# A change to a kernel

A Trainium2 kernel in Tile. Each change is traced through the code before it is run; then its result is given, and at the end why.

## The inputs

From the reference program:

~~~python
D_MODEL = 1024
BATCH = 1
SEQ = 256
DEPTH = 1
MEM_LEN = 256
HEAD_DIM = 64
MIX_WIDTH = D_MODEL
DA_WIDTH = MIX_WIDTH // 2
SB_WIDTH = MIX_WIDTH - DA_WIDTH
DA_HEADS = DA_WIDTH // (2 * HEAD_DIM)
DA_V = 2 * HEAD_DIM
SB_HEADS = SB_WIDTH // HEAD_DIM
DA_Q_COLS = DA_HEADS * 2 * HEAD_DIM
DA_K_COLS = DA_HEADS * 2 * HEAD_DIM
DA_V_COLS = DA_HEADS * DA_V
SB_COLS = SB_HEADS * HEAD_DIM
IN_COLS = DA_Q_COLS + DA_K_COLS + DA_V_COLS + 3 * SB_COLS
ROT_DIM = HEAD_DIM // 4
ROPE_THETA = 500000.0
X_HEADS = 4
X_HEAD_DIM = D_MODEL // X_HEADS
D_FF = 4 * D_MODEL
Q_BLOCK = 128
EPS = 1e-6
CHUNK = 64
MLA_HEADS = 8
MLA_Q_RANK = 384
MLA_KV_RANK = 256
MLA_NOPE = 64
MLA_ROPE = 32
MLA_V = 64
MLA_QK = MLA_NOPE + MLA_ROPE
ROPE_THETA_2 = 10000.0
RWKV_HEADS = 8
RWKV_HEAD = 64
RWKV_DIM = RWKV_HEADS * RWKV_HEAD
W_LORA = 64
A_LORA = 64
G_LORA = 128
LN_X_EPS = 64e-5
MIX_WIDTH_2 = MLA_HEADS * MLA_V + RWKV_DIM
MLA_COLS = MLA_Q_RANK + MLA_KV_RANK + MLA_ROPE
PEER_HEADS = 8
def setup_inputs(seed=0):
    out = dict(first_inputs(seed))
    for name, value in second_inputs(seed + 1).items():
        if name != "x":
            out[name + "_2"] = value
    return out
def setup_inputs(seed=0):
    import zlib
    import numpy as np
    out = dict(_drawn_inputs(seed))
    spreads = {}
    factors = {'g_subln': 2.806,
     'g_cross': 7.766,
     'g_mem': 6.357,
     'g_cq_2': 5.359,
     'g_qnorm_2': 5.255,
     'g_knorm_2': 5.545,
     'g_attn_out_2': 24.994,
     'ln_x_w_2': 51.645,
     'ln_x_b_2': 55.638,
     'g_ffn_2': 18.121,
     'r_k_2': 3.914}
    for name, (base, spread) in spreads.items():
        noise = np.random.default_rng([zlib.crc32(name.encode()), seed]).standard_normal(out[name].shape)
        drawn = base * np.exp(spread * noise) if base else spread * noise
        out[name] = __import__('jax').numpy.asarray(drawn.astype(out[name].dtype))
    for name, factor in factors.items():
        out[name] = (out[name] * factor).astype(out[name].dtype)
    return out
~~~

## The kernel

This version passes the check below. Parts that the changes do not touch are left out, as marked.

~~~python
import math
from contextlib import ExitStack
import numpy as np
import concourse.bass as bass
import concourse.tile as tile
from concourse import mybir
F32 = mybir.dt.float32
F32R = mybir.dt.float32r
BF = mybir.dt.bfloat16
F16 = mybir.dt.float16
I32 = mybir.dt.int32
U32 = mybir.dt.uint32
AF = mybir.ActivationFunctionType
OP = mybir.AluOpType
AX = mybir.AxisListType
PSUM = bass.MemoryType.PSUM
P = 128
T = 256
D = 1024
KC = D // P
EPS = 1e-6
NEG = -1e30
GS = 2.0 ** 15
LN_SET = "natural_log_exp_and_others"
RAW_BUFS = 3
HI_BUFS = 3
LO_BUFS = 2
U_FIRST = 40
ATT_BUFS = 2
LIN_PS = 4
POOL_ALL = 44
POOL_MOD = 3
AHEAD_A = 2
AHEAD_X = 2
AHEAD_O = 1
MLA_STEPS = 1
LIGHT = False
MLA_PRIO = 500
def _cols(v, width=None):
    v = np.asarray(v).reshape(-1)
    if v.size % P:
        v = np.concatenate([v, np.zeros(P - v.size % P, v.dtype)])
    return np.ascontiguousarray(v.reshape(-1, P).T)
def _stat(w):
    k, n = w.shape
    return np.ascontiguousarray(
        w.reshape(k // P, P, n // P, P).transpose(2, 1, 0, 3).reshape(n // P, P, k))
def _mov(w):
    k, n = w.shape
    return np.ascontiguousarray(
        w.reshape(k // 256, 2, P, n // 512, 512).transpose(3, 0, 2, 1, 4).reshape(n // 512, k // 256, P, 1024))
def _actT(x):
    t, d = x.shape
    return np.ascontiguousarray(x.T.reshape(d // P, P, t).transpose(1, 0, 2))
PV_LAYOUT = {}
def _pv(inputs):
    g = lambda n: np.asarray(inputs[n]).reshape(-1)
    rot = np.arange(96)
    rot[64:80], rot[80:96] = np.arange(80, 96), np.arange(64, 80)
    items = [("g_mix", g("g_mix")), ("g_cross", g("g_cross")), ("g_mem", g("g_mem")), ("g_mlp", g("g_mlp")),
# ... lines 61 to 63 left out
             ("k_k", g("k_k_2")), ("k_a", g("k_a_2")), ("r_k", g("r_k_2")), ("ln_w", g("ln_x_w_2")),
             ("ln_b", g("ln_x_b_2")), ("g_qn", g("g_qnorm_2")), ("g_kn", g("g_knorm_2")),
             ("g_qnr", g("g_qnorm_2")[rot]), ("g_knr", g("g_knorm_2")[rot])]
    cols, at = [], 0
    for n, v in items:
        c = _cols(v)
        PV_LAYOUT[n] = (at, at + c.shape[1])
        at += c.shape[1]
        cols.append(c)
    return np.ascontiguousarray(np.concatenate(cols, axis=1))
CL = {}
# ... lines 75 to 97 left out
    same = i[:, None] // 64 == i[None, :] // 64
# ... lines 99 to 106 left out
    f2 = np.float32(10000.0) ** (-np.arange(16, dtype=f) / f(16))
# ... lines 108 to 113 left out
    at, cols = 0, []
# ... lines 115 to 119 left out
def prep(inputs):
    I = {k: np.asarray(v) for k, v in inputs.items()}
    A = {}
# ... lines 123 to 164 left out
def body(tc, A, out, dbg=None, upto=99):
    nc = tc.nc
    dbg = dbg or {}
    V, S, G, PE = nc.vector, nc.scalar, nc.gpsimd, nc.tensor
    es = ExitStack()
    with es:
        const = es.enter_context(tc.tile_pool(name="const", bufs=1))
        wp = es.enter_context(tc.tile_pool(name="wp", bufs=1))
        psw = es.enter_context(tc.tile_pool(name="ps", bufs=1, space=PSUM))
        keep = es.enter_context(tc.tile_pool(name="keep", bufs=1))
        cnt = [0]
        def nm(s):
            cnt[0] += 1
            return f"{s}_{cnt[0]}"
        def plin():
            return psw.tile([P, 512], F32, tag="lin", name=nm("lin"), bufs=LIN_PS)
        def pw():
            return psw.tile([P, 512], F32, tag="w", name=nm("w"), bufs=8 - LIN_PS)
        def dump(name, ap):
            if name in dbg:
                nc.sync.dma_start(dbg[name], ap)
        tc.keep_in_program_order(S.preload_act_table_set(LN_SET))
        pv = const.tile(list(A["pv"].shape), F32, name="pv")
        nc.sync.dma_start(pv, A["pv"])
        xt = keep.tile([P, KC, T], F32, name="h")
        for j in range(4):
            nc.sync.dma_start(xt[:, 2 * j:2 * j + 2], A["xT"][:, 2 * j:2 * j + 2])
        def load(src, n=1024):
            raw = wp.tile([P, 1024], F32, tag="raw", name=nm("raw"), bufs=RAW_BUFS)
            nc.sync.dma_start(raw[:, :n], src)
            return raw
        ahead = [load(A["w_in_s"][0])]
        x0p = es.enter_context(tc.tile_pool(name="x0p", bufs=1))
        x2s = ExitStack()
        es.callback(x2s.close)
        x2p = x2s.enter_context(tc.tile_pool(name="x2p", bufs=1, side="right"))
        pre = ExitStack()
        es.callback(pre.close)
        early = pre.enter_context(tc.tile_pool(name="early", bufs=1))
        x1s = ExitStack()
        es.callback(x1s.close)
        x1p = x1s.enter_context(tc.tile_pool(name="x1p", bufs=1))
        xpools = (x0p, x1p, x2p)
        skv = ExitStack()
        kvp = skv.enter_context(tc.tile_pool(name="xkv", bufs=1))
        s1 = ExitStack()
        st = s1.enter_context(tc.tile_pool(name="st1", bufs=1))
        basic = const.tile([P, 2 * P], F32, name="basic")
        cst1 = st.tile([P, 6 * P], F32, name="cst1")
        cst = early.tile([P, CL["inv"][0] - 8 * P], F32, name="cst")
        nc.sync.dma_start(basic, A["consts"][:, :2 * P])
        pi = st.tile([P, 2, T], I32, name="posi")
        for j in range(2):
            nc.sync.dma_start(pi[:, j], bass.AP(tensor=A["pos"].tensor, offset=A["pos"].offset + j * T, ap=[[0, P], [1, T]]))
        inv = const.tile([P, 2], F32, name="inv")
# ... lines 220 to 223 left out
        lv = st.tile([P, 256], F32, name="lv")
        nc.sync.dma_start(lv, bass.AP(tensor=A["lam"].tensor, offset=A["lam"].offset, ap=[[0, P], [1, 256]]))
        nc.sync.dma_start(cst, A["consts"][:, 8 * P:CL["inv"][0]])
        def C(n):
            a, b = CL[n]
            for o, w, t_ in ((0, 2 * P, basic), (2 * P, 6 * P, cst1)):
                if o <= a < o + w:
                    return t_[:, a - o:b - o]
            return cst[:, a - 8 * P:b - 8 * P]
        def pvc(n, j=0):
            a, _ = PV_LAYOUT[n]
            return pv[:, a + j:a + j + 1]
        ident, ones, bones = C("ident"), C("ones"), C("bones")
        bias = const.tile([P, 5], F32, name="bias")
        EPSC, EPSX, LN20, HALFPI, NEPS = (bias[:, i:i + 1] for i in range(5))
        EPSB = {EPS: EPSC, 64e-5: EPSX}
# ... lines 240 to 244 left out
        identb = early.tile([P, P], BF, name="identb")
        mb1 = st.tile([P, 2, 2, P], BF, name="maskb1")
        mbc = early.tile([P, 2, P], BF, name="maskbc")
        def masks():
            G.tensor_copy(identb, ident)
            for dst, n in ((mb1[:, 0], "caus"), (mb1[:, 1], "strictT"), (mbc, "chunkm")):
                for j in range(2):
                    G.tensor_copy(dst[:, j], C(n))
        def split(raw, n=1024, eng=V):
            hi = wp.tile([P, 1024], F32R, tag="hi", name=nm("hi"), bufs=HI_BUFS)
            S.activation(hi[:, :n], raw[:, :n], AF.Copy)
            lo = wp.tile([P, 1024], F32R, tag="lo", name=nm("lo"), bufs=LO_BUFS)
            eng.tensor_tensor(lo[:, :n], raw[:, :n], hi.bitcast(F32)[:, :n], op=OP.subtract)
            return hi, lo
        def slab(src, n=1024, eng=V):
            return split(load(src, n), n, eng)
        def mm3(ps, lh, ll, rh, rl, start, stop):
            PE.matmul(ps, lhsT=lh, rhs=rh, start=start, stop=False)
            PE.matmul(ps, lhsT=lh, rhs=rl, start=False, stop=False)
            PE.matmul(ps, lhsT=ll, rhs=rh, start=False, stop=stop)
        def act_split(dst, src, j, scale=None):
            hi, lo = dst
            if scale is None:
                S.activation(hi[:, j], src, AF.Copy)
                V.tensor_tensor(lo[:, j], src, hi.bitcast(F32)[:, j], op=OP.subtract)
            else:
                S.activation(hi[:, j], src, AF.Identity, scale=scale)
                V.scalar_tensor_tensor(lo[:, j], src, scale, hi.bitcast(F32)[:, j], op0=OP.mult, op1=OP.subtract)
        class Blocks:
            def __init__(self, tiles):
                self.tiles = tiles
            def __getitem__(self, i):
                return self.tiles[i[1] // 2][(i[0], i[1] % 2) + i[2:]]
            def bitcast(self, dt):
                return Blocks([t_ and t_.bitcast(dt) for t_ in self.tiles])
        def x0(name, p, i, dt=F32R):
            return x0p.tile([P, 2, T], dt, tag=f"x0{p}{i}", name=nm(name + p))
        def xpair(name, slot):
            if slot == 0:
                return tuple(Blocks([x0(name, p, i) for i in range(4)]) for p in "hl")
            return tuple(xpools[slot].tile([P, KC, T], F32R, tag=f"x{slot}{p}", name=nm(name + p)) for p in "hl")
        def xslot(name, slot, shape):
            return [xpools[slot].tile([P] + shape, F32, tag=f"x{slot}{p}", name=nm(name + p)) for p in "hl"]
        def pair(pool, k, name, n=T):
            return (pool.tile([P, k, n], F32R, name=nm(name + "h")), pool.tile([P, k, n], F32R, name=nm(name + "l")))
        def lin_part(ps, x, w, k, nb, c0, c1):
            if ahead:
                wh, wl = split(ahead.pop(0))
            else:
                wh, wl = slab(w[nb][:, c0 * P:c1 * P], (c1 - c0) * P)
            for c in range(c0, c1):
                o = (c - c0) * P
                mm3(ps[:, :T], wh[:, o:o + P], wl[:, o:o + P], x[0][:, c], x[1][:, c], c == 0, c == k - 1)
        def lin_T(x, w, k, nbs, evac):
            for nb in nbs:
                ps = plin()
                for c in range(0, k, 8):
                    lin_part(ps, x, w, k, nb, c, min(k, c + 8))
                evac(nb, ps[:, :T])
        class Lin2:
            def __init__(self, x, w, evac, nbs=range(8), cut=4):
                self.a, self.evac, self.nbs, self.cut, self.ps = (x, w, KC), evac, list(nbs), cut, {}
            def ahead(self, n):
                for nb in self.nbs[len(self.ps):len(self.ps) + n]:
                    self.ps[nb] = plin()
                    lin_part(self.ps[nb], *self.a, nb, 0, self.cut)
            def finish(self):
                for nb in self.nbs:
                    if nb in self.ps:
                        lin_part(self.ps[nb], *self.a, nb, self.cut, KC)
                        self.evac(nb, self.ps[nb][:, :T])
                    else:
                        lin_T(*self.a, [nb], self.evac)
# ... lines 318 to 331 left out
        def tok3(ps, xh, xl, wh, wl, start, stop):
            PE.matmul(ps, lhsT=xh, rhs=wh, start=start, stop=False)
            PE.matmul(ps, lhsT=xh, rhs=wl, start=False, stop=False)
            PE.matmul(ps, lhsT=xl, rhs=wh, start=False, stop=stop)
        def rsq(dst, ss, n, eps=EPS, newton=None, tag="n", light=False, am=None):
            S.activation(dst, ss, AF.Ln, scale=1.0 / n, bias=EPSB[eps][:dst.shape[0]] if eps else 0.0)
            ins = S.activation(dst, dst, AF.Exp, scale=-0.5)
            if newton is not None or am is not None:
                if am is None:
                    am = newton.tile(list(dst.shape), F32, tag=tag + "a", name=nm("am"), bufs=1)
                if light:
                    S.activation(am, ss, AF.Identity, scale=-0.5 / n, bias=NEPS[:dst.shape[0]])
                else:
                    V.tensor_scalar(am, ss, -0.5 / n, -0.5 * eps, op0=OP.mult, op1=OP.add)
                for _ in range(2):
                    (G if light else V).tensor_tensor(am, am, dst, op=OP.mult)
                V.scalar_tensor_tensor(dst, am, 1.5, dst, op0=OP.add, op1=OP.mult)
            return ins
        def sumsq(pool, src, j, k, ps, mat=None, scale=None, bufs=2):
            q = pool.tile([P, T], F32, tag="sq" if bufs == 2 else "sq0", name=nm("sq"), bufs=bufs)
            if scale is None:
                S.activation(q, src, AF.Square)
            else:
                S.activation(q, src, AF.Square, scale=scale)
            PE.matmul(ps[:, :T], lhsT=ones if mat is None else mat, rhs=q, start=j == 0, stop=j == k - 1)
        class SumSq:
            def __init__(self, pool, k, tag=""):
                self.pool, self.k, self.n = pool, k, 0
                self.acc = pool.tile([P, T], F32, tag="sqa" + tag, name=nm("sqa"), bufs=1) if k > 1 else None
            def add(self, src, scale=None):
                last = self.n == self.k - 1
                q = self.acc if self.n == 0 and not last else self.pool.tile([P, T], F32, tag="sq", name=nm("sq"), bufs=2)
                if scale is None:
                    S.activation(q, src, AF.Square)
                else:
                    S.activation(q, src, AF.Square, scale=scale)
                if 0 < self.n and not last:
                    G.tensor_tensor(self.acc, self.acc, q, op=OP.add)
                self.n += 1
                self.q = q
            def ps(self):
                p_ = pw()
                if self.acc is not None:
                    PE.matmul(p_[:, :T], lhsT=ones, rhs=self.acc, start=True, stop=False)
                PE.matmul(p_[:, :T], lhsT=ones, rhs=self.q, start=self.acc is None, stop=True)
                return p_
        def rcol(dst, r):
            ps = pw()
            for t in range(2):
                PE.matmul(ps[:, t:t + 1], lhsT=r[0:1, t * P:t * P + P], rhs=ones[0:1, 0:1], start=t == 0, stop=t == 1,
                          skip_group_check=True)
            V.tensor_copy(dst, ps[:, 0:2])
        def trig(eng, j, dst_c, dst_s):
            INV2PI = 1.0 / (2 * math.pi)
            MAGIC = 1.5 * 2 ** 23
            PI = 3.1415925
            c1, c2 = 6.28125, 0.0019340515136718750
            c3 = 2 * math.pi - c1 - c2
            if eng is V:
                ang, kf, r = (st.tile([P, T], F32, tag=n, name=nm("trig"), bufs=2) for n in ("qraw", "t1", "t2"))
            else:
                ang, kf, r, t_ = (st.tile([P, T], F32, name=nm("trig")) for _ in range(4))
# ... lines 394 to 408 left out
        def sines(tabs_):
            S.activation(tabs_[:, 1], tabs_[:, 1], AF.Sin)
            S.activation(tabs_[:, 0], tabs_[:, 0], AF.Sin, bias=HALFPI)
        tabs = early.tile([P, 4, T], F32, name="tabs")
        tabs1 = st.tile([P, 2, T], F32, name="tabs1")
        mc = st.tile([P, 2, T], F32, name="mc")
# ... lines 415 to 419 left out
        rb = st.tile([P, T], F32, name="rb")
# ... lines 421 to 428 left out
        rc = st.tile([P, 2], F32, name="rc")
        rcol(rc, rb)
        rC = st.tile([P, T], F32, name="rC")
        rS = st.tile([P, T], F32, name="rS")
        V.tensor_tensor(rC, rb, tabs1[:, 0], op=OP.mult)
        V.tensor_tensor(rS, rb, tabs1[:, 1], op=OP.mult)
        qk = st.tile([P, 16, T], F32, name="qk")
        vv = st.tile([P, 2, 2, 512], F32, name="vv")
        rb8 = st.tile([P, T], F32, name="rb8")
        V.tensor_scalar(rb8, rb, 0.125, None, op0=OP.mult)
        def ev1(nb, ps):
            if nb < 8:
                raw = st.tile([P, T], F32, tag="qraw", name=nm("qraw"), bufs=2)
# ... lines 442 to 444 left out
                t1 = st.tile([P, T], F32, tag="t1", name=nm("t1"), bufs=2)
                t2 = st.tile([P, T], F32, tag="t2", name=nm("t2"), bufs=2)
# ... lines 447 to 451 left out
        def ev1v(n, t, ps):
            S.activation(vv[:, n, t], ps, AF.Copy, scale=rc[:, t:t + 1])
# ... lines 454 to 458 left out
        lamt = early.tile([P, 4], F32, name="lamt")
        lp = st.tile([P, 2, 64], F32, name="lp")
# ... lines 461 to 470 left out
        dump("lam", lamt)
        def emit_y(pool, yp, j, src, r0=0, r1=P):
            S.activation(yp[0][r0:r1, j], src[r0:r1], AF.Copy)
            V.tensor_tensor(yp[1][r0:r1, j], src[r0:r1], yp[0].bitcast(F32)[r0:r1, j], op=OP.subtract)
        ms = xpair("ms", 2)
        kT = kvp.tile([P, KC, T], F32, name="xkT")
        xv = kvp.tile([P, 2, D], F32, name="xv")
        mts = ExitStack()
        mtp = mts.enter_context(tc.tile_pool(name="memt", bufs=1))
        mt = mtp.tile([P, KC, T], F32, name="memT")
# ... lines 481 to 486 left out
        rm = kvp.tile([P, T], F32, name="rm")
        rsq(rm, ssp[:, :T], D, newton=kvp)
        rmc = kvp.tile([P, 2], F32, name="rmc")
        rcol(rmc, rm)
        mts.close()
        gsub = early.tile([P, 1], F32, name="gsub")
        V.tensor_scalar(gsub, pvc("g_subln"), 0.8, None, op0=OP.mult)
        s2 = ExitStack()
        at = s2.enter_context(tc.tile_pool(name="att", bufs=ATT_BUFS, reuse_waits="tile"))
        y = xpair("y", 1)
        spans = [(0, P), (P, 3 * P)]
        def diff_head(h):
# ... lines 499 to 508 left out
            sm = at.tile([P, 12], F32, tag="sm", name=nm("sm"))
# ... lines 510 to 514 left out
            e = at.tile([P, 2, 3 * P], F32, tag="e", name=nm("e"))
# ... lines 516 to 523 left out
            w = at.tile([P, 3 * P], F32, tag="w", name=nm("w"))
# ... lines 525 to 531 left out
            wt = at.tile([P, 3 * P], F32, tag="wt", name=nm("wt"))
# ... lines 533 to 538 left out
            sq = at.tile([P, T], F32, tag="sq", name=nm("sq"))
            S.activation(sq, o[:, :T], AF.Square)
            PE.matmul(o[:, T:], lhsT=ones, rhs=sq, start=False, stop=True, skip_group_check=True)
            r = at.tile([P, T], F32, tag="r", name=nm("r"))
            rsq(r, o[:, T:], 128, newton=at)
            yo = at.tile([P, T], F32, tag="yo", name=nm("yo"))
# ... lines 545 to 547 left out
        def stick_pair(j):
            zs, sps = [], []
            for i in range(2):
# ... lines 551 to 559 left out
                a = at.tile([P, 3 * P], F32, tag="sa", name=nm("sa"))
# ... lines 561 to 563 left out
                sp = at.tile([P, 3 * P], F32, tag="sp", name=nm("sp"))
# ... lines 565 to 568 left out
            for i in range(2):
# ... lines 570 to 573 left out
                ex = at.tile([P, 3 * P], F32, tag="ex", name=nm("ex"))
# ... lines 575 to 582 left out
        def chain(fn, ns):
            for n in ns:
                yield from fn(n)
        def mix(it, lin, per):
            for f in lin:
                f()
                for _ in range(per):
                    next(it, None)
            for _ in it:
                pass
# ... lines 593 to 598 left out
        def dump_pair(name, pr):
            if name in dbg:
                with tc.tile_pool(name="dbg", bufs=1) as dp:
                    f = dp.tile([P, KC, T], F32, name="dbg" + name)
                    V.tensor_tensor(f, pr[0].bitcast(F32), pr[1].bitcast(F32), op=OP.add)
                    dump(name, f)
# ... lines 605 to 610 left out
        st = s3.enter_context(tc.tile_pool(name="st3", bufs=1))
        xs = xpair("xs3", 0)
        class Res:
            def __init__(self, pool, xs, gname, mul=None):
                self.pool, self.xs, self.gname, self.mul, self.sq = pool, xs, gname, mul, SumSq(pool, KC)
            def __call__(self, nb, ps):
                h = xt[:, nb]
                if self.mul is None:
                    V.tensor_tensor(h, ps, h, op=OP.add)
                else:
                    t_ = self.pool.tile([P, T], F32, tag="rt", name=nm("rt"), bufs=2)
                    V.tensor_tensor(t_, ps, self.mul, op=OP.mult)
                    V.tensor_tensor(h, t_, h, op=OP.add)
                if self.xs is not None:
                    act_split(self.xs, h, nb, self.gname(nb))
                self.sq.add(h)
# ... lines 627 to 630 left out
        rq = st.tile([P, T], F32, name="rq")
        rsq(rq, res.sq.ps()[:, :T], D, newton=st)
        qT = st.tile([P, KC, T], F32, name="xqT")
        s4 = ExitStack()
        at = s4.enter_context(tc.tile_pool(name="xatt", bufs=2))
        xo = xpair("xo", 1)
        def xhead(h):
            pT = at.tile([P, 2, T], F32, tag="xpT", name=nm("xpT"), bufs=4)
            for q in range(2):
# ... lines 640 to 643 left out
                sm = at.tile([P, 3], F32, tag="xsm", name=nm("xsm"))
                V.tensor_reduce(sm[:, 0:1], s_[:, :T], axis=AX.X, op=OP.max)
                V.tensor_scalar(sm[:, 0:1], sm[:, 0:1], -1.0 / 16, None, op0=OP.mult)
                e = at.tile([P, T], F32, tag="xe", name=nm("xe"))
# ... lines 648 to 655 left out
        pTs = []
        def xout(hs):
            for h in hs:
                o = pw()
                for j in range(2):
                    for k in range(2):
                        PE.matmul(o[:, j * T:j * T + T], lhsT=xv[:, k, (2 * h + j) * P:(2 * h + j + 1) * P], rhs=pTs[h][:, k],
                                  start=j == 0 and k == 0, stop=j == 1 and k == 1, skip_group_check=True)
                ov = o.rearrange("p (a k) -> p a k", a=2)
                S.activation(xo[0][:, 2 * h:2 * h + 2], ov, AF.Copy)
                V.tensor_tensor(xo[1][:, 2 * h:2 * h + 2], ov, xo[0].bitcast(F32)[:, 2 * h:2 * h + 2], op=OP.subtract)
        def evq(nb, ps):
            V.tensor_tensor(qT[:, nb], ps, rq, op=OP.mult)
            if nb % 2 == 1:
                pTs.append(xhead(nb // 2))
# ... lines 671 to 688 left out
        ml = s5.enter_context(tc.tile_pool(name="mlp", bufs=1))
        rl2 = ml.tile([P, T], F32, name="rl2")
# ... lines 691 to 693 left out
        def evup(nb, ps):
            u = ml.tile([P, T], F32, tag="u", name=nm("u"), bufs=3)
            S.activation(u, ps, AF.Relu)
            S.activation(a_[0][:, nb], u, AF.Square)
            sq = ml.tile([P, T], F32, tag="usq", name=nm("usq"), bufs=2)
            V.tensor_tensor(sq, u, u, op=OP.mult)
            V.tensor_tensor(a_[1][:, nb], sq, a_[0].bitcast(F32)[:, nb], op=OP.subtract)
        lin_T(xs2, A["w_up"], KC, range(32), evup)
        gg = early.tile([P, KC], F32, name="gg")
# ... lines 703 to 706 left out
        spill = nc.dram_tensor("spill", (P, KC, T), F32, kind="Internal").ap()
        ss5 = SumSq(ml, KC, "5")
        class Res2(Res):
            def __call__(self, nb, ps):
                super().__call__(nb, ps)
                nc.sync.dma_start(spill[:, nb], xt[:, nb])
                ss5.add(xt[:, nb], scale=pvc("g_final", nb))
# ... lines 714 to 716 left out
        m5 = ml.tile([P, T], F32, name="m5")
# ... lines 718 to 720 left out
        r5 = early.tile([P, T], F32, name="r5")
        last = rsq(r5, m5, D, eps=0.0, newton=ml)
        r4 = early.tile([P, T], F32, name="r4")
# ... lines 724 to 728 left out
        ml = s6.enter_context(tc.tile_pool(name="mla", bufs=2, side="right", reuse_waits="tile"))
        st = s6.enter_context(tc.tile_pool(name="st6", bufs=1, reuse_waits="tile"))
        R, K = xt[:, 0:4], xt[:, 4:8]
        Vc = st.tile([P, 4, T], F32, name="Vc")
        kro = ml.tile([96, T], F32, name="kro", bufs=1)
        wag = st.tile([P, 2, T], F32, name="wag")
        wa, gl = wag[:, 0], wag[:, 1]
        lora = st.tile([P, 1024], F32, tag="KR", name="lora", bufs=2)
        nc.sync.dma_start(lora, A["lora"])
        mx = pair(st, 5, "mlax")
        cqp, ckp = [m[:, 0:3] for m in mx], [m[:, 3:5] for m in mx]
        ssk = [SumSq(ml, 3), None]
        rqk = [ml.tile([P, T], F32, name=n, bufs=1) for n in ("rq2", "rk2")]
        def ev2(nb, ps):
            if nb < 5:
                c = ml.tile([P, T], F32, tag="prd", name=nm("cq"))
# ... lines 745 to 754 left out
            else:
                b = nb - 6
                pr = ml.tile([P, T + 1], F32, tag="pr", name=nm("pr"))
                G.memset(pr[:, 0:1], 0.0)
                V.tensor_tensor(pr[:, 1:], ps, r5, op=OP.mult)
                d = ml.tile([P, T], F32, tag="prd", name=nm("prd"))
# ... lines 761 to 763 left out
        CDEC = math.exp(-0.5)
        rst = ml.tile([P, T], F32, tag="r96", name="rst", bufs=1)
# ... lines 766 to 772 left out
        par = lambda h: slice((h % 2) * 64, (h % 2) * 64 + 64)
        def gates():
            S.activation(wa[0:64], wa[0:64], AF.Tanh)
            S.activation(gl, gl, AF.Sigmoid)
        def gate_out():
            for j in range(4):
                p_ = pw()
                PE.matmul(p_[:, :T], lhsT=lora[:, 512 + j * P:512 + j * P + P], rhs=gl, start=True, stop=True)
                S.activation(gt[j // 2][:, j % 2], p_[:, :T], AF.Copy)
        def rwkv(g):
            gs = slice(2 * g, 2 * g + 2)
            t4 = lambda tag: st.tile([P, 2, 2, T], F32, name=f"{tag}{g}")
# ... lines 785 to 813 left out
            kr = st.tile([P, 2, 2, T], F32, name=f"kr{g}")
            V.tensor_tensor(kr[:, :, 0], sw, kk, op=OP.mult)
            V.tensor_tensor(kr[:, :, 1], Lam, R[:, gs], op=OP.mult)
            lend = st.tile([P, 2, 4], F32, name=f"lend{g}")
# ... lines 818 to 829 left out
            KR = st.tile([P, 2, 4, 2, 64], F32, tag="KR", name=nm("KR"), bufs=2)
            tk = st.tile([P, 3, 2, 256], F32, name=f"tk{g}")
# ... lines 832 to 843 left out
            if g == 0:
                AB, KB = (st.tile([P, 2, 4, 2, P], F32, name=n) for n in ("AB0", "KB0"))
            else:
                AB, KB = xslot("AB", 2, [2, 4, 2, P])
# ... lines 848 to 861 left out
            Z, X, Q = z4(p1), z4(p2), z4(p3)
# ... lines 863 to 906 left out
            KU = KB[:, :, :, 0].rearrange("p t h (a d) -> p t h a d", a=2)
# ... lines 908 to 929 left out
            M, N = mn(R[:, gs]), mn(K[:, gs])
# ... lines 931 to 957 left out
            Y = kr[:, :, 0]
# ... lines 959 to 976 left out
            V.scalar_tensor_tensor(Yc, p_.rearrange("p (a t) -> p a t", a=2), -1.0 / 64, Y, op0=OP.mult, op1=OP.add)
            S.activation(sq, Yc, AF.Square)
            p2_ = pw()
            PE.matmul(p2_, lhsT=bones, rhs=sq, start=True, stop=True)
            rsq(fl(rr_), p2_, 64, 64e-5)
            V.tensor_tensor(Yc, Yc, rr_, op=OP.mult)
            for i in range(2):
                V.tensor_scalar(Yc[:, i], Yc[:, i], pvc("ln_w", 2 * g + i), pvc("ln_b", 2 * g + i), op0=OP.mult, op1=OP.add)
            V.tensor_tensor(Yc, Yc, Vc[:, gs], op=OP.add)
            V.tensor_tensor(Yc, Yc, gt[g], op=OP.mult)
            for p, y_ in zip("hl", y2):
                y_.tiles[2 + g] = x0("y2", p, 2 + g)
            yh, yl = (y_.tiles[2 + g] for y_ in y2)
            S.activation(yh, Yc, AF.Copy)
            V.tensor_tensor(yl, Yc, yh.bitcast(F32), op=OP.subtract)
            yield
        def mla():
            rq2, rk2 = rqk
            rk2c = ml.tile([P, 2], F32, name="rk2c", bufs=1)
            rcol(rk2c, rk2)
            mv = [ml.tile([P, 512], F32, name=f"mv{i}", bufs=1) for i in range(2)]
            wh, wl = slab(A["w_uv"])
            for t in range(2):
                ps = plin()
                ts = slice(t * P, t * P + P)
                for k in range(2):
                    ks = slice(k * 512, k * 512 + 512)
                    tok3(ps, ckp[0][:, k, ts], ckp[1][:, k, ts], wh[:, ks], wl[:, ks], k == 0, k == 1)
                S.activation(mv[t], ps, AF.Copy, scale=rk2c[:, t:t + 1])
            G.memset(kro[0:64], 0.0)
            krg = ml.tile([96, T], F32, name="krg", bufs=1)
            p_ = plin()
            PE.matmul(p_[0:96, :T], lhsT=C("rot2")[0:96, 0:96], rhs=kro, start=True, stop=True)
            rr = slice(64, 96)
            V.tensor_tensor(krg[rr], kro[rr], tabs[rr, 2], op=OP.mult)
            kr2 = ml.tile([96, T], F32, tag="pr", name="kr2")
            V.tensor_tensor(kr2[rr], p_[rr, :T], tabs[rr, 3], op=OP.mult)
            V.tensor_tensor(krg[rr], krg[rr], kr2[rr], op=OP.add)
            wuk = slab(A["w_uk"])
            yield
            def norm96(src, gdst, tag):
                S.activation(src, src, AF.Square)
                p_ = plin()
                PE.matmul(p_[0:96], lhsT=ones[0:96, 0:96], rhs=src, start=True, stop=True)
                r = ml.tile([96, 512], F32, tag=tag, name=nm("r96"), bufs=1)
                rsq(r, p_[0:96], 96, am=src.rearrange("p a t -> p (a t)"), light=LIGHT)
                V.tensor_tensor(gdst, gdst, r.rearrange("p (a t) -> p a t", a=2), op=OP.mult)
            def att(h, qg, kg):
                nonlocal o_mla
                i = h % 2
                s_ = plin()
                PE.matmul(s_[:, 0:P], lhsT=qg[:, i, 0:P], rhs=kg[:, i, 0:P], start=True, stop=False, skip_group_check=True)
                PE.matmul(s_[:, P:3 * P], lhsT=qg[:, i, P:T], rhs=kg[:, i], start=False, stop=False, skip_group_check=True)
                diag = s_.rearrange("p (a k) -> p a k", a=4)[:, 0:3:2]
                PE.matmul(diag, lhsT=identb, rhs=mbc, start=False, stop=True, skip_group_check=True)
                sm = ml.tile([P, 6], F32, tag="msm", name=nm("msm"))
                e = ml.tile([P, 3 * P], F32, tag="me", name=nm("me"))
                for q, (k0, k1) in enumerate(((0, P), (P, 3 * P))):
                    V.tensor_reduce(sm[:, q:q + 1], s_[:, k0:k1], axis=AX.X, op=OP.max, negate=True)
                    S.activation(e[:, k0:k1], s_[:, k0:k1], AF.Exp, bias=sm[:, q:q + 1], accum_out=sm[:, 2 + q:3 + q])
                V.reciprocal(sm[:, 4:6], sm[:, 2:4])
                for q, (k0, k1) in enumerate(((0, P), (P, 3 * P))):
                    S.activation(e[:, k0:k1], e[:, k0:k1], AF.Copy, scale=sm[:, 4 + q:5 + q])
                t_ = plin()
                for j in range(3):
                    PE.transpose(t_[:, j * P:j * P + P], e[:, j * P:j * P + P], ident)
                pT = ml.tile([P, 3 * P], F32, tag="mpT", name=nm("mpT"))
                S.activation(pT, t_[:, :3 * P], AF.Copy)
                if i == 0:
                    o_mla = plin()
                o = o_mla
                rs = par(h)
                hs = slice(h * 64, h * 64 + 64)
                PE.matmul(o[rs, :T], lhsT=mv[0][:, hs], rhs=pT[:, :T], start=True, stop=False, skip_group_check=True)
                PE.matmul(o[rs, P:T], lhsT=mv[1][:, hs], rhs=pT[:, T:], start=False, stop=True, skip_group_check=True)
                if i == 1:
                    ss = plin()
                    sumsq(ml, o[:, :T], 0, 1, ss, mat=bones)
                    r = ml.tile([P, T], F32, tag="prd", name=nm("mr"))
                    rsq(r, ss[:, :T], 64)
                    yo = ml.tile([P, T], F32, tag="prd", name=nm("myo"))
                    V.scalar_tensor_tensor(yo, o[:, :T], pvc("g_attn_out", h // 2), r, op0=OP.mult, op1=OP.mult)
                    emit_y(ml, y2, h // 2, yo)
            o_mla = None
            todo = []
            for h in range(8):
                i = h % 2
                if i == 0:
                    qf, qg, kf, kg = (ml.tile([96, 2, T], F32, tag=n, name=nm(n), bufs=1 + n.endswith("g"))
                                      for n in ("qf", "qg", "kf", "kg"))
                    G.tensor_copy(kf[rr], kro[rr, None].to_broadcast([32, 2, T]))
                    G.tensor_copy(kg[rr], krg[rr, None].to_broadcast([32, 2, T]))
                ps = plin()
                for k in range(3):
                    blk = 3 * h + k
                    if blk % 8 == 0:
                        wuq = slab(A["w_uq"][blk // 8], 768)
                    b = (blk % 8) * 96
                    mm3(ps[0:96, :T], wuq[0][:, b:b + 96], wuq[1][:, b:b + 96], cqp[0][:, k], cqp[1][:, k], k == 0, k == 2)
                V.tensor_tensor(qf[:, i], ps[0:96, :T], rq2[0:96], op=OP.mult)
                p_ = plin()
                PE.matmul(p_[0:96, :T], lhsT=C("rot2")[0:96, 0:96], rhs=qf[:, i], start=True, stop=True)
                t2 = ml.tile([96, T], F32, tag="pr", name=nm("mt2"))
                V.tensor_tensor(t2, p_[0:96, :T], tabs[0:96, 1], op=OP.mult)
                G.tensor_tensor(qg[:, i], qf[:, i], tabs[0:96, 0], op=OP.mult)
                G.tensor_tensor(qg[:, i], qg[:, i], t2, op=OP.add)
                ps = plin()
                for k in range(2):
                    b = (2 * h + k) * 64
                    mm3(ps[0:64, :T], wuk[0][:, b:b + 64], wuk[1][:, b:b + 64], ckp[0][:, k], ckp[1][:, k], k == 0, k == 1)
                V.tensor_tensor(kf[0:64, i], ps[0:64, :T], rk2[0:64], op=OP.mult)
                S.activation(kg[0:64, i], kf[0:64, i], AF.Copy, scale=pvc("g_kn")[0:64])
                if i == 1:
                    norm96(qf, qg, "r96")
                    norm96(kf, kg, "n96a")
                    yield
                    for a in todo:
                        att(*a)
                        yield
                    todo = [(h - 1, qg, kg), (h, qg, kg)]
            for a in todo:
                att(*a)
                yield
        w2 = lambda nbs: lin_T(xs5, A["w_in2"], KC, nbs, ev2)
        r0, r1, m_ = rwkv(0), rwkv(1), mla()
        go = lambda it, n=1: [next(it, None) for _ in range(n)]
        w2([18, 19])
        with tc.issue_after(last.ins):
            pre_s = S.preload_act_table_set("sigmoid_and_others")
        with tc.issue_after(pre_s.ins):
            gates()
            go(r0)
            go(r1)
            pre_l = tc.keep_in_program_order(S.preload_act_table_set(LN_SET))
        with tc.issue_after(pre_l.ins):
            go(r0)
        w2([10, 11])
        go(r0)
        w2([6, 7, 14, 15])
        go(r0, 2)
        go(r1)
        w2([12, 13])
        go(r1)
        w2([8, 9, 16, 17, 0, 1, 2, 3, 4, 5])
        go(r1, 2)
        y2 = tuple(Blocks([None] * 4) for _ in "hl")
        for p, y_ in zip("hl", y2):
# ... lines 1124 to 1126 left out
        done = object()
        live = [(r0, 1), (m_, MLA_STEPS), (r1, 1)]
        lo2 = Lin2(y2, A["w_o"], None, [0, 1, 4, 5, 2, 3, 6, 7], cut=6)
        while live:
            for it, n in list(live):
                for _ in range(n):
                    with tc.high_priority(offset=MLA_PRIO * (it is m_)):
                        end = next(it, done) is done
                    if end:
                        live.remove((it, n))
# ... lines 1137 to 1143 left out
        st = s7.enter_context(tc.tile_pool(name="st7", bufs=1))
        for j in (0, 2, 1, 3):
            nc.sync.dma_start(xt[:, 2 * j:2 * j + 2], spill[:, 2 * j:2 * j + 2])
            for i in (2 * j, 2 * j + 1):
                V.scalar_tensor_tensor(xt[:, i], xt[:, i], pvc("g_final", i), r4, op0=OP.mult, op1=OP.mult)
        res = Res(st, xs6, lambda j: pvc("g_ffn", j))
        lo2.evac = res
        lo2.finish()
        dump("x3", xt)
        rf = keep.tile([P, T], F32, name="rf")
        rsq(rf, res.sq.ps()[:, :T], D, newton=st)
        s7.close()
        pre.close()
        if upto <= 6:
            return
        gap = es.enter_context(tc.tile_pool(name="ga", bufs=1, reuse_waits="tile"))
        GA = gap.tile([P, P, T], F32, name="GA")
# ... lines 1161 to 1176 left out
        gp = es.enter_context(tc.tile_pool(name="gp", bufs=1, side="right", reuse_waits="tile"))
        small = gp
        at_ = [40 * T]
        def carve(n, *dims):
            flat = GA.rearrange("p a t -> p (a t)")[:, at_[0]:at_[0] + n]
            at_[0] += n
            names = "abcde"[:len(dims)]
            return flat.rearrange(f"p ({' '.join(names)}) -> p {' '.join(names)}", **dict(zip(names[:-1], dims[:-1])))
        v16, n16 = (carve(512, 2, 16, 16) for _ in range(2))
        u16 = carve(512, 2, 16, 16).bitcast(U32)
        def top16(src, scratch, vals, idx):
            V.max(vals[:, 0:8], src)
            V.max_index(idx[:, 0:8], vals[:, 0:8], src)
            V.match_replace(scratch, vals[:, 0:8], src, -3e38)
            V.max(vals[:, 8:16], scratch)
            V.max_index(idx[:, 8:16], vals[:, 8:16], scratch)
# ... lines 1193 to 1198 left out
        io = small.tile([P, P], F32, name="io")
        G.iota(io, pattern=[[1, P]], base=0, channel_multiplier=0, allow_small_or_imprecise_dtypes=True)
# ... lines 1201 to 1237 left out
        pk = small.tile([P, 3, T], F32, name="pk")
# ... lines 1239 to 1245 left out
        def g_group(g, done):
            q = slice(4 * g, 4 * g + 4)
            o1 = gp.tile([P, 4, P], F16, tag="o1", name=nm("o1"), bufs=2)
            o2 = gp.tile([P, 4, P], F32, tag="o2", name=nm("o2"), bufs=2)
# ... lines 1250 to 1254 left out
            oh = gp.tile([P, 4, P], F16, tag="oh", name=nm("oh"), bufs=2)
            ol = gp.tile([P, 4, P], F16, tag="ol", name=nm("ol"), bufs=2)
# ... lines 1257 to 1269 left out
        def u_pair(c, td):
# ... lines 1271 to 1285 left out
            if td:
                u = gp.tile([P, 2, T], F32, tag="ug", name=nm("ug"), bufs=2)
# ... lines 1288 to 1303 left out
        for c in range(0, P, 2):
            w2 = GA[:, c:c + 2]
            wh_ = gp.tile([P, 2, T], F32R, tag="o1", name=nm("wh"), bufs=2)
            wl_ = gp.tile([P, 2, T], F32R, tag="o2", name=nm("wl"), bufs=2)
# ... lines 1308 to 1321 left out
        for t in range(2):
            for d in range(2):
                o = gp.tile([P, 512], F32, tag="ug", name=nm("o"), bufs=2)
                (V.tensor_copy if d else S.copy)(o, acc[t][d])
                nc.sync.dma_start(out[t * P:t * P + P, d * 512:d * 512 + 512], o)
def kernel(**inputs):
    import concourse.bacc as _bacc
    from concourse.bass_utils import run_bass_kernel_spmd as _run
    nc = _bacc.Bacc("TRN2", target_bir_lowering=False, num_devices=1)
    arrays = prep(inputs)
    aps = {n: nc.dram_tensor(n, a.shape, mybir.dt.from_np(a.dtype), kind="ExternalInput").ap() for n, a in arrays.items()}
    out = nc.dram_tensor("out", (T, D), F32, kind="ExternalOutput").ap()
    with tile.TileContext(nc, schedule_with_timeline_sim=True) as tc:
        body(tc, aps, out)
    r = _run(nc, [arrays], core_ids=[0])
    return r.results[0]["out"].reshape(1, T, D)
~~~

## The check

Each version is built for the chip and then run in the instruction-level simulator with its race detector on. The run must end, and the outputs must be finite and agree with the reference within bounds. A version can fail by a data race, a semaphore race, a deadlock, NaN or inf, wrong values, a read of memory that it has not written, or a refusal by the build. The simulator fills memory that was never written with NaN and refuses most reads of bytes that still belong to an earlier tile. Tile gives a tile its slot at its first write; tiles of one tag take their slots in the order in which the code first writes them, while other ready work may be reordered; a deadlock over slots is found when the kernel is built. The race detector takes semaphore waits and drains, with what follows from them, as order. Queue order serves between TensorE's matmuls and transposes, except in the row-tile case below; on another engine it does not order a compute instruction's write after an earlier compute instruction's read, whatever the distance. It also counts as data races, when nothing orders them, two engines on one PSUM bank and 32-partition quadrant, reads included; two matmuls from different row tiles of one tiling mode into one bank and quadrant; and two Pool instructions in which different Q7 cores both read or both write the same 16 partitions, the cores being counted from each operand's start partition. A wait on an engine's compute instruction covers its earlier compute instructions. Most reads of SBUF or PSUM bytes last written under another tensor's name are refused, padding included.

## Change 1, to the kernel above

~~~diff
--- before.py
+++ after.py
@@ -34,8 +34,9 @@
 AHEAD_X = 2
 AHEAD_O = 1
 MLA_STEPS = 1
-LIGHT = False
+LIGHT = True
 MLA_PRIO = 500
+ORDER = 0
 def _cols(v, width=None):
     v = np.asarray(v).reshape(-1)
     if v.size % P:
@@ -1014,16 +1015,19 @@
             V.tensor_tensor(krg[rr], krg[rr], kr2[rr], op=OP.add)
             wuk = slab(A["w_uk"])
             yield
+            f2 = lambda a: a.rearrange("p a t -> p (a t)")
+            b2 = lambda a: a[:, None].to_broadcast([a.shape[0], 2, T])
+            two = lambda n: ml.tile([96, 2, T], F32, tag=n, name=nm(n), bufs=1 + n.endswith("g"))
+            spans = ((0, P), (P, 3 * P))
+            wuq = [None]
             def norm96(src, gdst, tag):
                 S.activation(src, src, AF.Square)
                 p_ = plin()
                 PE.matmul(p_[0:96], lhsT=ones[0:96, 0:96], rhs=src, start=True, stop=True)
                 r = ml.tile([96, 512], F32, tag=tag, name=nm("r96"), bufs=1)
-                rsq(r, p_[0:96], 96, am=src.rearrange("p a t -> p (a t)"), light=LIGHT)
-                V.tensor_tensor(gdst, gdst, r.rearrange("p (a t) -> p a t", a=2), op=OP.mult)
-            def att(h, qg, kg):
-                nonlocal o_mla
-                i = h % 2
+                rsq(r, p_[0:96], 96, am=f2(src), light=LIGHT)
+                V.tensor_tensor(f2(gdst), f2(gdst), r, op=OP.mult)
+            def scores(i, qg, kg):
                 s_ = plin()
                 PE.matmul(s_[:, 0:P], lhsT=qg[:, i, 0:P], rhs=kg[:, i, 0:P], start=True, stop=False, skip_group_check=True)
                 PE.matmul(s_[:, P:3 * P], lhsT=qg[:, i, P:T], rhs=kg[:, i], start=False, stop=False, skip_group_check=True)
@@ -1031,72 +1035,87 @@
                 PE.matmul(diag, lhsT=identb, rhs=mbc, start=False, stop=True, skip_group_check=True)
                 sm = ml.tile([P, 6], F32, tag="msm", name=nm("msm"))
                 e = ml.tile([P, 3 * P], F32, tag="me", name=nm("me"))
-                for q, (k0, k1) in enumerate(((0, P), (P, 3 * P))):
+                for q, (k0, k1) in enumerate(spans):
                     V.tensor_reduce(sm[:, q:q + 1], s_[:, k0:k1], axis=AX.X, op=OP.max, negate=True)
                     S.activation(e[:, k0:k1], s_[:, k0:k1], AF.Exp, bias=sm[:, q:q + 1], accum_out=sm[:, 2 + q:3 + q])
                 V.reciprocal(sm[:, 4:6], sm[:, 2:4])
-                for q, (k0, k1) in enumerate(((0, P), (P, 3 * P))):
-                    S.activation(e[:, k0:k1], e[:, k0:k1], AF.Copy, scale=sm[:, 4 + q:5 + q])
+                for q, (k0, k1) in enumerate(spans):
+                    if q:
+                        S.activation(e[:, k0:k1], e[:, k0:k1], AF.Copy, scale=sm[:, 4 + q:5 + q])
+                    else:
+                        V.tensor_scalar(e[:, k0:k1], e[:, k0:k1], sm[:, 4 + q:5 + q], None, op0=OP.mult)
+                return e
+            def outputs(h, e, o):
                 t_ = plin()
                 for j in range(3):
                     PE.transpose(t_[:, j * P:j * P + P], e[:, j * P:j * P + P], ident)
                 pT = ml.tile([P, 3 * P], F32, tag="mpT", name=nm("mpT"))
                 S.activation(pT, t_[:, :3 * P], AF.Copy)
-                if i == 0:
-                    o_mla = plin()
-                o = o_mla
-                rs = par(h)
-                hs = slice(h * 64, h * 64 + 64)
+                if o is None:
+                    o = plin()
+                rs, hs = par(h), slice(h * 64, h * 64 + 64)
                 PE.matmul(o[rs, :T], lhsT=mv[0][:, hs], rhs=pT[:, :T], start=True, stop=False, skip_group_check=True)
-                PE.matmul(o[rs, P:T], lhsT=mv[1][:, hs], rhs=pT[:, T:], start=False, stop=True, skip_group_check=True)
-                if i == 1:
-                    ss = plin()
-                    sumsq(ml, o[:, :T], 0, 1, ss, mat=bones)
+                PE.matmul(o[rs, P:T], lhsT=mv[1][:, hs], rhs=pT[:, T:], start=False, stop=False, skip_group_check=True)
+                if h % 2 == 1:
+                    sq = ml.tile([P, T], F32, tag="sq", name=nm("sq"), bufs=2)
+                    S.activation(sq, o[:, :T], AF.Square)
+                    PE.matmul(o[:, T:], lhsT=bones, rhs=sq, start=False, stop=True, skip_group_check=True)
                     r = ml.tile([P, T], F32, tag="prd", name=nm("mr"))
-                    rsq(r, ss[:, :T], 64)
+                    rsq(r, o[:, T:], 64)
                     yo = ml.tile([P, T], F32, tag="prd", name=nm("myo"))
                     V.scalar_tensor_tensor(yo, o[:, :T], pvc("g_attn_out", h // 2), r, op0=OP.mult, op1=OP.mult)
                     emit_y(ml, y2, h // 2, yo)
-            o_mla = None
-            todo = []
-            for h in range(8):
-                i = h % 2
-                if i == 0:
-                    qf, qg, kf, kg = (ml.tile([96, 2, T], F32, tag=n, name=nm(n), bufs=1 + n.endswith("g"))
-                                      for n in ("qf", "qg", "kf", "kg"))
-                    G.tensor_copy(kf[rr], kro[rr, None].to_broadcast([32, 2, T]))
-                    G.tensor_copy(kg[rr], krg[rr, None].to_broadcast([32, 2, T]))
+                return o
+            def project(j):
+                qf, qg, kf, kg = (two(n) for n in ("qf", "qg", "kf", "kg"))
+                G.tensor_copy(kf[rr], kro[rr, None].to_broadcast([32, 2, T]))
+                G.tensor_copy(kg[rr], krg[rr, None].to_broadcast([32, 2, T]))
                 ps = plin()
-                for k in range(3):
-                    blk = 3 * h + k
-                    if blk % 8 == 0:
-                        wuq = slab(A["w_uq"][blk // 8], 768)
-                    b = (blk % 8) * 96
-                    mm3(ps[0:96, :T], wuq[0][:, b:b + 96], wuq[1][:, b:b + 96], cqp[0][:, k], cqp[1][:, k], k == 0, k == 2)
-                V.tensor_tensor(qf[:, i], ps[0:96, :T], rq2[0:96], op=OP.mult)
+                for i in range(2):
+                    for k in range(3):
+                        blk = 3 * (2 * j + i) + k
+                        if blk % 8 == 0:
+                            wuq[0] = slab(A["w_uq"][blk // 8], 768)
+                        b = (blk % 8) * 96
+                        mm3(ps[0:96, i * T:i * T + T], wuq[0][0][:, b:b + 96], wuq[0][1][:, b:b + 96], cqp[0][:, k],
+                            cqp[1][:, k], i + k == 0, i + k == 3)
+                V.tensor_tensor(qf, ps[0:96].rearrange("p (a t) -> p a t", a=2), b2(rq2[0:96]), op=OP.mult)
+                ps = plin()
+                for i in range(2):
+                    for k in range(2):
+                        b = (2 * (2 * j + i) + k) * 64
+                        mm3(ps[0:64, i * T:i * T + T], wuk[0][:, b:b + 64], wuk[1][:, b:b + 64], ckp[0][:, k], ckp[1][:, k],
+                            i + k == 0, i + k == 2)
+                V.tensor_tensor(kf[0:64], ps[0:64].rearrange("p (a t) -> p a t", a=2), b2(rk2[0:64]), op=OP.mult)
+                S.activation(kg[0:64], kf[0:64], AF.Copy, scale=pvc("g_kn")[0:64])
+                return qf, qg, kf, kg
+            def rotate(qf, qg):
                 p_ = plin()
-                PE.matmul(p_[0:96, :T], lhsT=C("rot2")[0:96, 0:96], rhs=qf[:, i], start=True, stop=True)
-                t2 = ml.tile([96, T], F32, tag="pr", name=nm("mt2"))
-                V.tensor_tensor(t2, p_[0:96, :T], tabs[0:96, 1], op=OP.mult)
-                G.tensor_tensor(qg[:, i], qf[:, i], tabs[0:96, 0], op=OP.mult)
-                G.tensor_tensor(qg[:, i], qg[:, i], t2, op=OP.add)
-                ps = plin()
-                for k in range(2):
-                    b = (2 * h + k) * 64
-                    mm3(ps[0:64, :T], wuk[0][:, b:b + 64], wuk[1][:, b:b + 64], ckp[0][:, k], ckp[1][:, k], k == 0, k == 1)
-                V.tensor_tensor(kf[0:64, i], ps[0:64, :T], rk2[0:64], op=OP.mult)
-                S.activation(kg[0:64, i], kf[0:64, i], AF.Copy, scale=pvc("g_kn")[0:64])
-                if i == 1:
+                PE.matmul(p_[0:96], lhsT=C("rot2")[0:96, 0:96], rhs=qf, start=True, stop=True)
+                t2 = ml.tile([96, 2, T], F32, tag="r96", name=nm("mt2"), bufs=1)
+                V.tensor_tensor(t2, p_[0:96].rearrange("p (a t) -> p a t", a=2), b2(tabs[0:96, 1]), op=OP.mult)
+                G.tensor_tensor(qg, qf, b2(tabs[0:96, 0]), op=OP.mult)
+                G.tensor_tensor(qg, qg, t2, op=OP.add)
+            prev = None
+            for j in range(5):
+                if j < 4:
+                    qf, qg, kf, kg = project(j)
+                    yield
+                if prev:
+                    e0 = scores(0, *prev)
+                if j < 4:
+                    rotate(qf, qg)
+                    norm96(kf, kg, "n96a")
+                yield
+                if prev:
+                    e1 = scores(1, *prev)
+                    o = outputs(2 * j - 2, e0, None)
+                if j < 4:
                     norm96(qf, qg, "r96")
-                    norm96(kf, kg, "n96a")
-                    yield
-                    for a in todo:
-                        att(*a)
-                        yield
-                    todo = [(h - 1, qg, kg), (h, qg, kg)]
-            for a in todo:
-                att(*a)
                 yield
+                if prev:
+                    outputs(2 * j - 1, e1, o)
+                prev = (qg, kg)
         w2 = lambda nbs: lin_T(xs5, A["w_in2"], KC, nbs, ev2)
         r0, r1, m_ = rwkv(0), rwkv(1), mla()
         go = lambda it, n=1: [next(it, None) for _ in range(n)]
@@ -1115,9 +1134,39 @@
         w2([6, 7, 14, 15])
         go(r0, 2)
         go(r1)
-        w2([12, 13])
-        go(r1)
-        w2([8, 9, 16, 17, 0, 1, 2, 3, 4, 5])
+        if ORDER == 0:
+            w2([12, 13])
+            go(r1)
+            w2([8, 9, 16, 17, 0, 1, 2, 3, 4, 5])
+        elif ORDER == 1:
+            w2([0, 1, 2, 3, 4, 5])
+            go(m_)
+            w2([12, 13])
+            go(r1)
+            go(m_)
+            w2([8, 9, 16, 17])
+        elif ORDER == 2:
+            w2([12, 13])
+            go(r1)
+            w2([0, 1, 2, 3, 4, 5])
+            go(m_)
+            w2([8, 9])
+            go(m_)
+            w2([16, 17])
+        elif ORDER == 3:
+            w2([12, 13])
+            go(r1)
+            w2([8, 9])
+            w2([0, 1, 2, 3, 4, 5])
+            go(m_)
+            w2([16, 17])
+            go(m_)
+        elif ORDER == 4:
+            w2([12, 13])
+            go(r1)
+            w2([3, 4, 0, 1, 2, 5])
+            w2([8, 9])
+            w2([16, 17])
         go(r1, 2)
         y2 = tuple(Blocks([None] * 4) for _ in "hl")
         for p, y_ in zip("hl", y2):
~~~

### Trace

1. The hunks in order.
 - `LIGHT = True`, `ORDER = 0`: `rsq` inside `norm96` changes engines for `am`.
 - Helpers `f2`, `b2`, `two`, `spans`, `wuq`; `norm96` uses flat views.
 - `att` is split into `scores` (`plin` s_, tags `msm`, `me`) and `outputs` (`plin` t_ and o, tags `mpT`, `sq`, `prd`). The first softmax scale moves to V. The sum of squares goes into `o[:, T:]`.
 - `project` fills both heads of a pair in one bank. `rotate` puts t2 under tag `r96` instead of `pr`.
 - The loop runs j = 0..4 with a one-pair lag and more yields.
 - The ORDER branches: branch 0 is the old code.

2. Light path. `S.activation(am, ss, AF.Identity, scale=-0.5 / n, bias=NEPS[:dst.shape[0]])` writes am = flat qf or kf, [96,512], from PSUM p_ [96,512]. Are the bias bytes written? `bias` has five columns and NEPS is the fifth. Its fill is in left-out lines 240 to 244, so the value cannot be read here. V's old form used -0.5·eps; with that value the result is the same. Identity is already used by `act_split`. The Square result in am is overwritten only after PE has read it as rhs; p_ feeds this read, so the order is also a data dependence.

3. Pool in the light path: `(G if light else V).tensor_tensor(am, am, dst, op=OP.mult)`, twice, all SBUF, start partition 0. For kf, core 4 writes partitions 64 to 79. `G.tensor_copy(kf[rr], ...)` starts at 64, so core 0 writes the same 64 to 79. Is this an unordered pair of cores? Within one j, the copy precedes `S.activation(src, src, AF.Square)`, which reads kf[0:96] and so waits for the copy. Then come PE, S Ln/Exp, S Identity, and the G multiply reads what S wrote. That is a cross-engine chain. From j to j+1, kf has one slot; its last access is `V.scalar_tensor_tensor(dst, am, 1.5, dst, ...)`, which waits for the second multiply. The next copy must wait for that V read before taking the slot. Both directions have semaphores between them. The two multiplies use the same cores. The Trainium skill's GPSIMD page asks for exactly such a wait when another core wrote the partitions.

4. qf and Pool: `G.tensor_tensor(qg, qf, b2(tabs[0:96, 0]))` and the add with t2 start at 0, as do the light multiplies on qf. kg is written on rows 64 to 95 by the copy, on 0 to 63 by S, then by V; no full-height Pool access of kg exists. Within each of these tiles nothing mixes cores; the copy into kg (core 0 on 64 to 79) and the products into qg (core 4 there) do, so that pair must be ordered too.

5. `project`, accumulation by hand. j=0: i=0,k=0 has start on ps[0:96, 0:256], which clears the bank's bits on quadrants 0 to 2. i=0,k=1,2 accumulate. i=1,k=0 writes columns 256:512 with start False: bits are clear, so it overwrites and sets them; its second and third products add. i=1,k=2 gives i+k=3, stop. No other pair gives 3. For kf: start at (0,0), stop at (1,1) where i+k=2. Does (0,2) exist? `range(2)` rules it out. The PSUM page of the Trainium skill gives this as a legal idiom for disjoint columns with first_mm only on the first.

6. Does the group check mind? `mm3` carries no `skip_group_check`, while `rcol` and `xout` set it for similar column splits. Each bank here has one start and one stop with everything between on the same bank, but the output region changes in the middle. What that check compares is not printed, and the Trainium skill does not say. This remains a risk that cannot be followed to a failure.

7. Slab slots. blk % 8 == 0 at blk 0 (j=0), 8 (j=1, i=0, k=2), 16 (j=2, i=1, k=1). LO_BUFS = 2: `wuk` holds one, wuq the other. At blk 8 the new lo needs the old wuq lo free; its last reader is blk 7's mm3, earlier on PE and needing nothing later. At blk 16 the same with blk 15. Index b reaches 7·96 = 672, +96 = 768. No cycle.

8. Operands. `V.tensor_tensor(qf, ps[0:96]...[96,2,256], b2(rq2[0:96]))`: one PSUM input, one broadcast SBUF input from partition 0. kf: [64,2,256] likewise. `PE.matmul(p_[0:96], ..., rhs=qf)`: 512 columns, one bank. `S.activation(kg[0:64], kf[0:64], ...)` is SBUF. Rows 64 to 95 of kf and kg come from the copies, so all rows read later are written under the current names.

9. Tag `r96`, one slot: t2 [96,2,256] is 2048 bytes, r [96,512] is 2048 bytes, no growth. First writes: rst, then t2(j) in `rotate`, r(j) in `norm96(qf...)`, t2(j+1). t2's last reader is the G add into qg; r's is the V product into qg. r(j) is written after t2(j) is done with, and neither tile's end needs a later holder of the slot.

10. qg and kg have two slots. At j=2, kg(2) needs kg(0), last read by `scores(1, *prev)` in iteration j=1, written earlier in the code. qf and kf have one slot; qf(j) ends in `norm96(qf, ...)` in iteration j, before project(j+1). `me` and `msm` have two slots: e0 and e1 of a pair fill both. e0 ends in `outputs(2j-2)`, e1 in `outputs(2j-1)`, both before the next `scores(0)`. No deadlock.

11. `plin`, four slots. o first written in the third segment, then norm96's p_, then after the yield t_ for the odd head: three tiles. s_, rotate p_ and the kf p_ all drain without o. At j=4 only s_, t_, o occur. Other generators' printed tiles use `pw`. Whatever lines 1137 to 1143 ask of `lo2` is unseen.

12. `outputs`, bits in o. Head 2j-2: start on o[0:64,:256] clears quadrants 0 and 1 over the bank; o[0:64,128:256] adds. Head 2j-1: the same on 64:128, quadrants 2 and 3. So o[:,256:] has clear bits everywhere when bones·sq arrives with start False: overwrite. The second head does not disturb the first's data. `S.activation(sq, o[:, :T])` precedes that matmul by data. S's Ln reads o[:,T:], and V's `yo` reads o[:, :T] after needing r, so S and V do not meet on the bank. `diff_head` prints the same Square-and-add sequence. `sq` keeps bufs=2.

13. `e` halves: V scales 0:128 by sm[:,4], S scales 128:384 by sm[:,5]. V's reciprocal precedes both; PE transposes follow both. All SBUF, legal.

14. Loop indices: j=1 gives heads 0 and 1 from prev = pair 0; j=4 gives 6 and 7, with `j < 4` skipping projection. norm96 of both q and k of pair j is finished in code order before pair j's scores in j+1. All four y2 halves for j = 0, 1 tiles are emitted. `spans` inside `mla` is local to it. ORDER 0 leaves the w2 order as it was.

15. Forecast: no race, slot cycle, stale read or wrong arithmetic follows from the printed lines. The riskiest new access is Pool's full-height write of kf against the copy at partition 64, closed by S's Square on one side and V's `scalar_tensor_tensor` on the other. The remaining doubt is the unseen group check on `mm3` across two column halves, and the unseen fill of NEPS. A pass is the likelier result.

Verdict before the run: it passes the check (chance of passing: 70 in 100).

### Result

The version passed the check.

## Why change 1 passed

A near version deadlocked:

~~~text
DeadlockException: Deadlock detected!
Tile kg_1068_6484 (needed by I-6486, InstTensorCopy from kernel.py::1069) is waiting for a slot of tag 'kg' of pool 'mla' (bufs=2); all of that tag's slots are held by kg_1014_6250, kg_952_5940.
Tile hi_976_6063 (needed by I-6064, InstActivation from kernel.py::256) is waiting for a slot of tag 'hi' of pool 'wp' (bufs=3); all of that tag's slots are held by hi_934_5849, hi_955_5946, hi_970_6026.
Tile lo_971_6028 (needed by I-6029, InstTensorTensor from kernel.py::258) is waiting for a slot of tag 'lo' of pool 'wp' (bufs=2); all of that tag's slots are held by lo_935_5851, lo_956_5948.
[cut]
~~~

From that version to this one (the hunks that bear on the fault; 4 others are left out):

~~~diff
--- before.py
+++ after.py
@@ -37,5 +37,5 @@
 LIGHT = True
 MLA_PRIO = 500
-ORDER = 1
+ORDER = 0
 def _cols(v, width=None):
     v = np.asarray(v).reshape(-1)
~~~

The version holds because, with `ORDER = 0`, the generator `m_` takes no step until every `w2([...])` call has been written.

Slots of a tag are first written in code order, and `LO_BUFS = 2`. In `mla`, `wuk = slab(A["w_uk"])` keeps one `lo` slot through all four head pairs, and the current `wuq` keeps the other.

The near version had `ORDER = 1` and, as line 1069 of its message and the tile names show, still the old `mla`. Its second `go(m_)` stops after the first `norm96` pair, with `wuk` and `wuq` live, and `w2([8, 9, 16, 17])` follows. Counting `nm` names identifies the tiles: lo_935 is `wuk`, lo_956 is `wuq`, and lo_971 is block 8's slab, which finds both slots held. Block 9's hi_976 then finds hi_934, hi_955 and hi_970 holding all three `hi` slots.

The later `mla` matmuls that would release `wuk` and `wuq` take `plin()` tiles written after those of `w2`, which cannot finish. So kg_1068 also waits on kg_952 and kg_1014; the message is cut, so this last link is likely.

The deciding rule is the code-order first write, from the check's statement, with the buffer counts in the code. In `ORDER = 0` the printed code puts no slab but those of `wuq` between `wuk` and its last reader; the left-out lines of `rwkv` and lines 1137 to 1143 are unseen. No run of `ORDER = 1` with the regrouped `mla` is shown.

On a chip. No chip run of this version is shown, and a pass in the simulator leaves that open.

The trace in hindsight. The forecast was right. 

Step 7 came nearest: it counted `wuk` and `wuq` as the two `lo` holders and found no cycle, but looked only at slabs inside `mla`. Step 14 noted that "ORDER 0 leaves the w2 order as it was" without saying that this keeps `w2` slabs away from those two holders.

Steps 3, 5, 10 and 12 stand when recounted: the Pool copy at partition 64, the single start and stop per bank, the two `kg` slots and the cleared upper half of `o`.

The pass settles step 6, since the simulator accepted `mm3` over two column halves, and shows that the `NEPS` fill of step 2 is good enough for the check. Steps 2 and 11 leaned on left-out lines.

To carry over. When a change moves one generator's segments among other users of a shared slab tag, count the slots held across each yield and check that the next slab in code order still has a free one.
